# A change to a kernel

A Trainium2 kernel in raw Bass. Each change is traced through the code before it is run; then its result is given, and at the end why.

## The inputs

From the reference program:

~~~python
D_MODEL = 1024
BATCH = 1
SEQ = 256
DEPTH = 2
ROPE_THETA = 500000.0
EPS = 1e-6
NEG = -1e30
Q_BLOCK = 128
GROUP_WIDTH = D_MODEL // 4
D_MIX = 4 * GROUP_WIDTH
MLA_HEADS = 4
MLA_NOPE = 64
MLA_ROPE = 32
MLA_QK = MLA_NOPE + MLA_ROPE
MLA_V = GROUP_WIDTH // MLA_HEADS
MLA_Q_RANK = 256
MLA_KV_RANK = 128
CONV_WIDTH = 3
SG_CHUNK = 128
SG_GROUPS = 4
SG_GDIM = GROUP_WIDTH // SG_GROUPS
MOBA_HEADS = 4
MOBA_HD = GROUP_WIDTH // MOBA_HEADS
MOBA_ROT = MOBA_HD // 4
MOBA_BLOCK = 256
MOBA_TOPK = 3
SPLIT_SIZES = (
    MLA_Q_RANK, MLA_KV_RANK, MLA_ROPE, GROUP_WIDTH,
    GROUP_WIDTH, GROUP_WIDTH, GROUP_WIDTH, GROUP_WIDTH,
    GROUP_WIDTH, GROUP_WIDTH, GROUP_WIDTH,
    GROUP_WIDTH, GROUP_WIDTH, GROUP_WIDTH, GROUP_WIDTH,
)
D_IN = 3488
D_POOL = D_MODEL // 2
POOL_WINDOWS = (2, 4, 8, 16)
N_POOL_GROUPS = len(POOL_WINDOWS)
POOL_GROUP = D_POOL // N_POOL_GROUPS
D_ATTN = D_MODEL // 2
HEAD_DIM = 64
N_HEADS = D_ATTN // HEAD_DIM
D_IN_2 = D_POOL + 3 * D_ATTN
def setup_inputs(seed=0):
    out = dict(first_inputs(seed))
    for name, value in second_inputs(seed + 1).items():
        if name != "x":
            out[name + "_2"] = value
    return out
def setup_inputs(seed=0):
    import zlib
    import numpy as np
    out = dict(_drawn_inputs(seed))
    spreads = {}
    factors = {'mla_q_norm_g': 6.355,
     'mla_kv_norm_g': 3.014,
     'mla_q_g': 4.115,
     'mla_k_nope_g': 6.266,
     'mla_k_rope_g': 7.763,
     'sg_ln_b': 4.148,
     'moba_q_g': 5.501,
     'moba_k_g': 7.067}
    for name, (base, spread) in spreads.items():
        noise = np.random.default_rng([zlib.crc32(name.encode()), seed]).standard_normal(out[name].shape)
        drawn = base * np.exp(spread * noise) if base else spread * noise
        out[name] = __import__('jax').numpy.asarray(drawn.astype(out[name].dtype))
    for name, factor in factors.items():
        out[name] = (out[name] * factor).astype(out[name].dtype)
    return out
~~~

## The kernel

This version passes the check below. Parts that the changes do not touch are left out, as marked.

~~~python
from contextlib import ExitStack
import numpy as np
import concourse.bass as bass
from concourse import mybir
from concourse.alu_op_type import AluOpType as ALU
F32 = mybir.dt.float32
F32R = mybir.dt.float32r
I32 = mybir.dt.int32
ACT = mybir.ActivationFunctionType
AX = mybir.AxisListType.X
PART = 128
D = 1024
S = 256
TILES = S // PART
# ... lines 15 to 17 left out
DEPTH = 2
GW = D // 4
D_IN = 3488
# ... lines 21 to 24 left out
HEADS = 8
MLA_HEADS, MLA_QK, MLA_NOPE, MLA_ROPE = 4, 96, 64, 32
HD = 64
COLS = {}
_at = 0
for _name, _n in (("cq", 256), ("ckv", 128), ("kr", 32), ("g_a", GW), ("c_h", GW), ("c_b", GW), ("c_c", GW),
                  ("g_b", GW), ("sg_u", GW), ("sg_v", GW), ("g_c", GW), ("mq", GW), ("mk", GW), ("mv", GW),
                  ("g_d", GW)):
    COLS[_name] = (_at, _at + _n)
# ... lines 34 to 56 left out
N_CONST = _at
# ... lines 58 to 86 left out
    return c
RAW = 6
SPLIT = 3
KC = 4
NC = 512
def column_chunks(width, order=None):
    blocks = order or range(-(-width // NC))
# ... lines 94 to 100 stand in the diff
def swiglu_chunks(width):
    cols = column_chunks(width)
    up = []
    for j in range(0, len(cols), 2):
        up += [("g",) + cols[j], ("g",) + cols[j + 1], ("u",) + cols[j], ("u",) + cols[j + 1]]
    return up, [("d",) + c for c in row_chunks(width)]
FFN_UP, FFN_DOWN = swiglu_chunks(D_FF)
# ... lines 108 to 118 left out
def build(nc, A):
    ctx = ExitStack()
    with ctx:
        def sb(name, shape, dt=F32, stack=ctx):
            name = f"{name}_sb"
            return stack.enter_context(nc.sbuf_tensor(name, shape, dt))
        def sem(name):
            return ctx.enter_context(nc.semaphore(name))
# ... lines 127 to 134 left out
        con = sb("con", [PART, N_CONST])
        gain = sb("gain", [PART, N_GAIN])
        pos = sb("pos", [PART, TILES], I32)
# ... lines 138 to 145 left out
        P = sb("P", [PART, TILES, D_IN], stack=mixed)
# ... lines 147 to 185 left out
        ps = ctx.enter_context(nc.psum_tensor("ps", [PART, 8, NC], F32))
        acc = ps[:, 0:4, :].rearrange("p (a t) n -> p a t n", a=2)
        tp = ps[:, 4:8, :]
        raw_landed = [sem(f"raw_landed{i}") for i in range(RAW)]
        hi_ready = sem("hi_ready")
        lo_ready = sem("lo_ready")
        split_used = sem("split_used")
# ... lines 193 to 198 stand in the diff
        gain_ready = sem("gain_ready")
        angle_ready = sem("angle_ready")
        trig_ready = sem("trig_ready")
        xs_ready = sem("xs_ready")
        xt_ps = sem("xt_ps")
        xt_f = sem("xt_f")
        xt_hi = sem("xt_hi")
        xt_lo = sem("xt_lo")
        gates_ready = sem("gates_ready")
        cn_ready = sem("cn_ready")
        cT_ps = sem("cT_ps")
        cT_ready = sem("cT_ready")
        sgT_ps = sem("sgT_ps")
        sgT_ready = sem("sgT_ready")
        z_ready = sem("z_ready")
        vn_ready = sem("vn_ready")
        mqk_ready = sem("mqk_ready")
# ... lines 216 to 222 stand in the diff
        qT_ps = sem("qT_ps")
        qT_ready = sem("qT_ready")
        s_ps = sem("s_ps")
        s_masked = sem("s_masked")
        p_ready = sem("p_ready")
        pT_ps = sem("pT_ps")
        pT_ready = sem("pT_ready")
        o_ps = sem("o_ps")
        o_ready = sem("o_ready")
# ... lines 232 to 256 left out
        def C(name):
            a, b = CONST[name]
            return con[:, a:b]
# ... lines 260 to 271 left out
        def seg(name):
            a, b = COLS[name]
            return P[:, :, a:b]
# ... lines 275 to 277 left out
        sgT = y[:, :, 512:768].rearrange("p t (g n) -> p t g n", g=2)
# ... lines 279 to 283 left out
        kc = P[:, :, 0:384].rearrange("p t (h n) -> p t h n", h=MLA_HEADS)
# ... lines 285 to 305 left out
        def sync_program(sp):
            hybrid0 = {"in": rows(A["w_in"], 0), "out": rows(A["w_out"], 0)}
# ... lines 308 to 311 left out
            with sp.Fori(1, DEPTH) as l:
                sp_part(sp, HYBRID, {"in": rows(A["w_in"], l), "out": rows(A["w_out"], l)},
                        AT_HYBRID + len(HYBRID), len(HYBRID), l - 1)
            for m, at in ((0, AT_MIX0), (1, AT_MIX1)):
                sp_part(sp, MIXER, {"in": rows(A["w_in_2"], m), "out": rows(A["w_out_2"], m)}, at)
                if m == 0:
                    sp_part(sp, FFN, {"g": rows(A["ffn_wg_2"], 0), "u": rows(A["ffn_wu_2"], 0),
                                      "d": rows(A["ffn_wd_2"], 0)}, AT_FFN)
# ... lines 320 to 322 left out
            wg, wu, wd = (A[n].rearrange("a e k n -> (a e) k n") for n in ("moe_wg_2", "moe_wu_2", "moe_wd_2"))
# ... lines 324 to 332 left out
                sp.nop()
            for i in range(SPLIT):
                _, *shape = MOE[i]
                sp_chunk(sp, rows(wg, 0), AT_MOE, i, shape, len(MOE), n_jobs)
            sp.wait_ge(y_ready, 1)
            sp.dma_start(A["out"].rearrange("b (t p) d -> p (b t) d", p=PART), y[:, :, :]).then_inc(out_written, 16)
# ... lines 339 to 347 stand in the diff
                if name == "sg_b":
                    src = src.rearrange("l g t -> (l g) t")
# ... lines 350 to 355 stand in the diff
                    "a (c p) n -> p (a c) n", p=PART)).then_inc(small_landed, 16)
                pool.dma_start(w_ukv[:, :], A["mla_w_ukv"][bass.ds(l, 1), :, :].rearrange(
                    "a p n -> p (a n)")).then_inc(small_landed, 16)
                pool.dma_start(sgw[:, :, :], A["sg_w"][bass.ds(l, 1), :, :, :].rearrange(
                    "a g t s -> t (a g) s")).then_inc(small_landed, 16)
                for name, (a, b) in BCAST.items():
                    src = A[name]
# ... lines 363 to 366 left out
            for m in range(2):
                pool.wait_ge(layer_done, DEPTH + 2 * m)
                pool.dma_start(sgw[:, :, :], A["w_pool_2"][m].rearrange("g c e -> c g e")).then_inc(small_landed, 16)
            pool.wait_ge(layer_done, DEPTH + 3)
            pool.dma_start(w_rt[:, :, :], A["w_router_2"].rearrange("a (c p) e -> p (a c) e", p=PART)).then_inc(small_landed, 16)
            pool.dma_start(fin_g[:, :], A["final_norm_2"].rearrange("(a d) -> a d", a=1).to_broadcast(
# ... lines 373 to 375 left out
        def act_hi(act, chunks, c0, i, per=0, l=0):
            _, _, n, _, k = chunks[i % len(chunks)]
# ... lines 378 to 392 left out
        def act_exps(act, att, h, scales):
# ... lines 394 to 397 left out
            nc.scalar.activation(pr[:, r, 0:128], sm[:, r, 0:128], ACT.Exp, bias=negm[:, h, 0:1],
                                 scale=scales[h], accum_out=den[:, h, 0:1])
            nc.scalar.activation(pr[:, r, 128:384], sm[:, r, 128:384], ACT.Exp, bias=negm[:, h, 1:2],
                                 scale=scales[h], accum_out=den[:, h, 1:2]).then_inc(p_ready, 1)
        def act_heads(act, att, heads, scales):
            for h in heads:
                act.wait_ge(pT_ps, HEADS * att + h + 1)
                if h >= 1:
                    act.wait_ge(o_ps, HEADS * att + h)
                nc.scalar.activation(pT, tp[:, 2, 0:384], ACT.Copy).then_inc(pT_ready, 1)
                if h + 2 < HEADS:
                    act_exps(act, att, h + 2, scales)
        def copy_proj(act, g, width, used):
            n0 = (HYBRID_ORDER if width == D_IN else MIXER_ORDER)[g] * NC
            n = min(NC, width - n0)
# ... lines 413 to 418 stand in the diff
            for i in range(SPLIT):
                act_hi(act, HYBRID, AT_HYBRID, i)
            n_in = len(column_chunks(D_IN))
            with act.Fori(0, DEPTH) as l:
                act_hiT(act, (l, None), True)
                scales = [MLA_QK ** -0.5] * 4 + [HD ** -0.5] * 4
                for i in range(n_in):
# ... lines 426 to 434 stand in the diff
                            last = nc.scalar.activation(xs[:, t, 384:640].rearrange("p (h n) -> p h n", h=MLA_HEADS),
                                                        kv_ps[:, t, :, 0:64], ACT.Square)
                        last.then_inc(sq_ready, 1)
                        for t in range(TILES):
# ... lines 439 to 464 stand in the diff
                last.then_inc(gates_ready, 1)
                act_hiT(act, (None, 2 * l + 1), False)
                for i in range(n_in, len(HYBRID)):
                    act_hi(act, HYBRID, AT_HYBRID, i + SPLIT, len(HYBRID), l)
            def mixer(m, at, accr):
                act_hiT(act, (DEPTH + 3 * m, None), True)
                n_in = len(column_chunks(D_IN2))
                att, scales = DEPTH + m, [HD ** -0.5] * HEADS
                for i in range(n_in):
# ... lines 474 to 484 left out
                    if i == 5:
                        act_exps(act, att, 0, scales)
                        act_exps(act, att, 1, scales)
                    if i >= 6:
                        act_heads(act, att, (2 * i - 12, 2 * i - 11), scales)
                act.wait_ge(dT_ps, m + 1)
                nc.scalar.activation(T[:, :], ps[:, 0:2, :].rearrange("p b n -> p (b n)"), ACT.Copy).then_inc(dT_ready, 1)
                act_heads(act, att, range(4, HEADS), scales)
# ... lines 493 to 498 left out
            def swiglu(chunks, n_up, at, tiles, sgb, hib, ups, jobsn, per=0, l=0, ahead=False, between=None):
                for i in range(len(chunks)):
                    if i + SPLIT < len(chunks) or ahead:
                        act_hi(act, chunks, at, i + SPLIT, per, l)
                    if i < n_up and i % 4 == 2:
# ... lines 504 to 507 left out
                        nc.scalar.activation(sgb[:, 0:tiles, 0:n], acc[:, 0, 0:tiles, 0:n], ACT.Silu).then_inc(acc_free[0], 1)
# ... lines 509 to 531 left out
            with act.Fori(0, n_jobs) as j:
# ... lines 533 to 540 left out
                for n in range(2):
                    act.wait_ge(split_used, number(AT_MOE, len(MOE) - 1 + n, len(MOE), j))
                    nc.scalar.activation(yg[:, n * NC:(n + 1) * NC], acc[:, n, 0, :], ACT.Copy).then_inc(acc_free[n], 1)
        V = nc.vector
        def dve_lo(dve, chunks, c0, i, per=0, l=0):
            _, _, n, _, k = chunks[i % len(chunks)]
            for c in range(0, k, k // 2):
                dve.wait_ge(hi_ready, 2 * c0 + 2 * i + (2 if c else 1) + 2 * per * l)
                op = V.tensor_tensor(wlo[i % SPLIT][:, c:c + k // 2, 0:n], raw[i % RAW][:, c:c + k // 2, 0:n],
                                     whi[i % SPLIT][:, c:c + k // 2, 0:n], ALU.subtract)
            op.then_inc(lo_ready, 1)
        def rsqrt(dve, v, out, tmp):
# ... lines 553 to 559 stand in the diff
                V.scalar_tensor_tensor(out=tmp, in0=tmp, scalar=-0.5, in1=v, op0=ALU.mult, op1=ALU.mult)
                dve.drain()
                V.scalar_tensor_tensor(out=out, in0=tmp, scalar=1.5, in1=out, op0=ALU.add, op1=ALU.mult)
            dve.drain()
        def norm_rows(dve, src, width, out, acol=0):
            for t in range(TILES):
                V.tensor_tensor_reduce(out=out[:, t, :], in0=src[:, t, :], in1=src[:, t, :], scale=1.0 / width,
# ... lines 567 to 585 left out
        def dve_masked(dve, att, h, mask, scales):
# ... lines 587 to 590 left out
            V.tensor_tensor(sm[:, r, :], tp[:, r, 0:384], mask, ALU.add)
# ... lines 592 to 595 left out
            V.tensor_scalar(negm[:, h, :], negm[:, h, :], -scales[h], None, ALU.mult).then_inc(s_masked, 1)
        def dve_heads(dve, att, heads, mask, scales, at_col):
            for h in heads:
                if h + 2 < HEADS:
                    dve_masked(dve, att, h + 2, mask, scales)
                dve.wait_ge(p_ready, HEADS * att + h + 1)
                V.reciprocal(rden[:, h, :], den[:, h, :])
                dve.drain()
                dve.wait_ge(o_ps, HEADS * att + h + 1)
                src = tp[:, 3, 0:2 * HD].rearrange("p (t n) -> p t n", t=TILES)
                at = at_col(h)
                V.tensor_tensor(y[:, :, at:at + HD], src, rden[:, h, :].unsqueeze(2).to_broadcast([PART, TILES, HD]),
                                ALU.mult).then_inc(o_ready, 1)
# ... lines 609 to 621 left out
        def add_out(dve, chunks, n_in, c0, accr, free0, per=0, l=0, last_part=False):
            for i in range(n_in, len(chunks)):
                if not last_part or i + SPLIT < len(chunks):
                    dve_lo(dve, chunks, c0, i + SPLIT, per, l)
                if i % 2:
# ... lines 627 to 629 left out
                    V.tensor_tensor(x[:, :, n0:n0 + NC], x[:, :, n0:n0 + NC], acc[:, g % 2, :, :],
                                    ALU.add).then_inc(acc_free[g % 2], 1)
            dve.drain()
        def latents(dve, l):
            dve.wait_ge(acc_free[0], 5 * l + 1)
            V.tensor_tensor(xs[:, :, 0:416], P[:, :, 0:416], P[:, :, 0:416], ALU.mult)
# ... lines 636 to 644 left out
            V.tensor_tensor(seg("cq"), seg("cq"), rs[:, 0:2].unsqueeze(2).to_broadcast([PART, TILES, 256]), ALU.mult)
            V.tensor_tensor(seg("ckv"), seg("ckv"), rs[:, 2:4].unsqueeze(2).to_broadcast([PART, TILES, 128]),
                            ALU.mult).then_inc(cn_ready, 1)
        def shared_k(dve, l):
            dve.wait_ge(small_landed, 16 * N_SMALL * (l + 1))
            kr = seg("kr")
# ... lines 651 to 656 left out
        def latents_T(dve, l):
            dve.wait_ge(cT_ps, l + 1)
            a_q, a_kv = GAIN_AT["mla_q_norm_g"][0], GAIN_AT["mla_kv_norm_g"][0]
            V.tensor_tensor(cT[:, 0:2, :], tp[:, 0, :].rearrange("p (c n) -> p c n", c=2),
                            gain[:, bass.ds(a_q + l * 2, 2)].unsqueeze(2).to_broadcast([PART, 2, S]), ALU.mult)
            V.tensor_scalar(cT[:, 2, :], tp[:, 1, 0:S], gain[:, bass.ds(a_kv + l, 1)], None,
                            ALU.mult).then_inc(cT_ready, 1)
        mqk = P[:, :, COLS["mq"][0]:COLS["mk"][1]]
        mqk4 = mqk.rearrange("p t (h n) -> p t h n", h=8)
        def block_stats(dve, l):
            dve.wait_ge(acc_free[1], 4 * l + 1)
            dve.wait_ge(acc_free[0], 5 * l + 2)
# ... lines 669 to 676 left out
        def block_qk(dve, l):
# ... lines 678 to 685 left out
            dve.sem_inc(mqk_ready, 1)
        def heads_qk(dve, l):
            dve.wait_ge(sq_ready, l + 1)
            V.tensor_reduce(stat[:, 24:32].rearrange("p (t h) -> p t h", t=TILES),
                            xs[:, :, 0:384].rearrange("p t (h n) -> p t h n", h=4), AX, ALU.add)
            V.tensor_reduce(stat[:, 32:40].rearrange("p (t h) -> p t h", t=TILES),
                            xs[:, :, 384:640].rearrange("p t (h n) -> p t h n", h=4), AX, ALU.add)
            dve.drain()
            V.tensor_scalar(stat[:, 24:32], stat[:, 24:32], 1.0 / MLA_QK, EPS, ALU.mult, ALU.add)
            V.tensor_scalar(stat[:, 32:40], stat[:, 32:40], 1.0 / MLA_NOPE, EPS, ALU.mult, ALU.add)
            dve.drain()
            rsqrt(dve, stat[:, 24:40], rs[:, 24:40], rs_tmp[:, 0:16])
            kv_ps = tp[:, 0:2, :].rearrange("p t (h n) -> p t h n", h=MLA_HEADS)
            dve.wait_ge(v_ready, l + 1)
            V.tensor_tensor(qn, tp[:, 2:4, 0:384].rearrange("p t (h n) -> p t h n", h=4),
                            rs[:, 24:32].rearrange("p (t h) -> p t h", t=TILES).unsqueeze(3)
                            .to_broadcast([PART, TILES, 4, MLA_QK]), ALU.mult)
            V.tensor_tensor(kc[:, :, :, 0:64], kv_ps[:, :, :, 0:64],
                            rs[:, 32:40].rearrange("p (t h) -> p t h", t=TILES).unsqueeze(3)
                            .to_broadcast([PART, TILES, 4, 64]), ALU.mult)
            V.tensor_copy(kc[:, :, :, 64:96], seg("kr").unsqueeze(2).to_broadcast([PART, TILES, 4, 32]))
            dve.drain()
        def heads_rope(dve, l):
            V.tensor_tensor(qn, qn, B("mla_q_g").unsqueeze(1).unsqueeze(1)
                            .to_broadcast([PART, TILES, 4, MLA_QK]), ALU.mult)
            V.tensor_tensor(kc[:, :, :, 0:64], kc[:, :, :, 0:64], B("mla_k_nope_g").unsqueeze(1).unsqueeze(1)
                            .to_broadcast([PART, TILES, 4, 64]), ALU.mult)
# ... lines 713 to 723 stand in the diff
            dve.drain()
            V.tensor_tensor(sgv, sgv, stat[:, 22:24].unsqueeze(2).to_broadcast([PART, TILES, GW]), ALU.add)
            dve.drain()
            V.tensor_tensor(sq, sgv, sgv, ALU.mult)
            dve.drain()
            V.tensor_reduce(stat[:, 22:24], sq, AX, ALU.add)
            dve.drain()
            V.tensor_scalar(stat[:, 22:24], stat[:, 22:24], 1.0 / GW, EPS, ALU.mult, ALU.add)
            dve.drain()
            rsqrt(dve, stat[:, 22:24], rs[:, 22:24], rs_tmp[:, 0:2])
            V.tensor_tensor(sgv, sgv, rs[:, 22:24].unsqueeze(2).to_broadcast([PART, TILES, GW]), ALU.mult)
            dve.drain()
            V.tensor_tensor(sgv, sgv, B("sg_ln_g").unsqueeze(1).to_broadcast([PART, TILES, GW]), ALU.mult)
            dve.drain()
            V.tensor_tensor(sgv, sgv, B("sg_ln_b").unsqueeze(1).to_broadcast([PART, TILES, GW]),
                            ALU.add).then_inc(vn_ready, 1)
        def hybrid_in(dve, l):
            scales = [MLA_QK ** -0.5] * 4 + [HD ** -0.5] * 4
            mask = C("causal")
            def at_col(h):
                return h * HD if h < 4 else 768 + (h - 4) * HD
            for i in range(len(column_chunks(D_IN))):
                dve_lo(dve, HYBRID, AT_HYBRID, i + SPLIT, len(HYBRID), l)
                if i == 1:
# ... lines 748 to 776 stand in the diff
            wof = [cw[:, j:j + 1, :].to_broadcast([PART, TILES, GW]) for j in range(3)]
            t_a = T[:, 0:512].rearrange("p (t n) -> p t n", t=TILES)
            V.tensor_tensor(ob, seg("c_h"), wof[2], ALU.mult)
            V.tensor_tensor(t_a, ps[:, 2, :].rearrange("p (t n) -> p t n", t=TILES), wof[1], ALU.mult)
            dve.drain()
            V.tensor_tensor(ob, ob, t_a, ALU.add)
            dve.drain()
            V.tensor_tensor(t_a, ps[:, 3, :].rearrange("p (t n) -> p t n", t=TILES), wof[0], ALU.mult)
            dve.drain()
            V.tensor_tensor(ob, ob, t_a, ALU.add)
            dve.wait_ge(mix_ps, l + 1)
            oc = y[:, :, 512:768]
            a_b = GAIN_AT["sg_b"][0]
            for t in range(TILES):
# ... lines 791 to 807 stand in the diff
            for _ in range(3):
                m = float(2.0 ** (np.floor(np.log2(rest)) - 7))
                parts.append(float(np.floor(rest / m) * m))
                rest -= parts[-1]
            parts.append(float(np.float32(rest)))
            ang = T[:, 0:64].rearrange("p (a t n) -> p a t n", a=2, t=TILES)
            turns = T[:, 64:96].rearrange("p (t n) -> p t n", t=TILES)
            posf = T[:, 96:98]
            V.tensor_copy(posf, pos[:, :])
# ... lines 817 to 838 left out
            dve.wait_ge(x_landed, 16)
# ... lines 840 to 843 left out
            with dve.Fori(0, DEPTH) as l:
# ... lines 845 to 850 left out
                dve.sem_inc(layer_done, 1)
            def mixer(m, at, accr):
# ... lines 853 to 856 left out
                att, mask, scales = DEPTH + m, C("dilated"), [HD ** -0.5] * HEADS
                def at_col(h):
                    return 512 + h * HD
                for i in range(n_in):
                    dve_lo(dve, MIXER, at, i + SPLIT)
                    if i == 5:
                        dve_masked(dve, att, 0, mask, scales)
                        dve_masked(dve, att, 1, mask, scales)
                    if i >= 6:
                        dve_heads(dve, att, (2 * i - 12, 2 * i - 11), mask, scales, at_col)
                dve_heads(dve, att, (4, 5), mask, scales, at_col)
                dve.wait_ge(z_ps, m + 1)
                for t in range(TILES):
                    V.tensor_copy(y[:, t, 0:512], ps[:, 2 + t, :])
# ... lines 871 to 874 left out
                dve_heads(dve, att, (6, 7), mask, scales, at_col)
# ... lines 876 to 881 left out
                dve.sem_inc(layer_done, 1)
            def swiglu(chunks, n_up, at, tiles, sgb, actb, hib, lob, ups, free0, jobsn, per=0, l=0, ahead=False, between=None):
                for i in range(len(chunks)):
                    if i + SPLIT < len(chunks) or ahead:
                        dve_lo(dve, chunks, at, i + SPLIT, per, l)
                    if i < n_up and i % 4 == 3:
# ... lines 888 to 890 left out
                        dve.wait_ge(acc_free[0], free0 + j + 1)
# ... lines 892 to 909 left out
            for n in range(2):
                V.tensor_tensor(x[:, :, n * NC:(n + 1) * NC], x[:, :, n * NC:(n + 1) * NC], acc[:, n, :, :],
                                ALU.add).then_inc(acc_free[n], 1)
            dve.drain()
            dve.sem_inc(layer_done, 1)
# ... lines 915 to 925 left out
            V.tensor_copy(lg[:, :, :], ps[:, 0, 0:16].rearrange("p (t e) -> p t e", t=TILES))
# ... lines 927 to 956 left out
            V.tensor_scalar(rank[:, :, :], ps[:, 1, 0:16].rearrange("p (t e) -> p t e", t=TILES), 1.0, None, ALU.add)
            V.tensor_scalar(over[:, :], ps[:, 1, 16:24], float(PART), None, ALU.is_gt)
# ... lines 959 to 1017 left out
        mm = nc.tensor.matmul
        def pe_chunk(pe, chunk, c0, i, banks, lhs, tiles, first, last, per=0, l=0):
            _, _, n, k0, k = chunk
            pe.wait_ge(lo_ready, number(c0, i + 1, per, l))
            for t in range(tiles):
                for c in range(k):
                    hi, lo = lhs(k0 + c, t)
                    out = banks[:, t, 0:n]
                    mm(out, lo, whi[i % SPLIT][:, c, 0:n], start=first and c == 0, stop=False)
                    mm(out, hi, wlo[i % SPLIT][:, c, 0:n], start=False, stop=False)
                    op = mm(out, hi, whi[i % SPLIT][:, c, 0:n], start=False, stop=last and c == k - 1)
# ... lines 1029 to 1032 left out
        def pe_linear(pe, chunks, i0, i1, c0, free, per=0, l=0, between=None):
            for i in range(i0, i1):
                g = i // 2
                if i % 2 == 0:
                    v = free(g)
                    if v is not None:
                        pe.wait_ge(acc_free[g % 2], v)
# ... lines 1040 to 1050 left out
        def pe_scores(pe, att, h, qk):
            if h >= 2:
                pe.wait_ge(s_masked, HEADS * att + h - 1)
            q, k = qk(h)
            mm(tp[:, h % 2, 0:128], q[:, 0:128], k[:, 0:128], start=True, stop=True)
            mm(tp[:, h % 2, 128:384], q[:, 128:256], k[:, :], start=True, stop=True).then_inc(s_ps, 1)
        def pe_heads(pe, att, heads, qk, v):
            for h in heads:
                pe.wait_ge(p_ready, HEADS * att + h + 1)
                if h >= 1:
                    pe.wait_ge(pT_ready, HEADS * att + h)
                for b in range(3):
                    op = nc.tensor.transpose(tp[:, 2, 128 * b:128 * b + 128], pr[:, h % 2, 128 * b:128 * b + 128],
                                             ident)
                op.then_inc(pT_ps, 1)
                if h + 2 < HEADS:
                    pe_scores(pe, att, h + 2, qk)
                pe.wait_ge(pT_ready, HEADS * att + h + 1)
                if h >= 1:
                    pe.wait_ge(o_ready, HEADS * att + h)
                mm(tp[:, 3, 0:HD], pT[:, 0:128], v(h, 0), start=True, stop=True)
# ... lines 1072 to 1078 stand in the diff
            n_in = len(column_chunks(D_IN))
            with pe.Fori(0, DEPTH) as l:
                pe_T(pe, 2 * l)
                pe.wait_ge(xt_lo, 4 * l + 2)
                def free(g):
                    if g < 2:
                        return (5 if g == 0 else 4) * l
                    return g // 2 + (5 if g % 2 == 0 else 4) * l
                def qk(h):
# ... lines 1088 to 1091 left out
                def v(h, t):
                    return (va if h < 4 else seg("mv"))[:, t, (h % 4) * HD:(h % 4 + 1) * HD]
                def between(i):
                    if i == 3:
                        pe.wait_ge(cn_ready, l + 1)
                        for c in range(3):
                            for t in range(TILES):
                                op = nc.tensor.transpose(
# ... lines 1100 to 1106 stand in the diff
                            for c in range(2):
                                mm(tp[:, 2 + t, 0:384], cT[:, c, t * PART:(t + 1) * PART], w_uq[:, c, :],
# ... lines 1109 to 1115 stand in the diff
                                for t in range(TILES):
                                    op = nc.tensor.transpose(
# ... lines 1118 to 1124 stand in the diff
                            for c in range(2):
                                for t in range(TILES):
                                    a = COLS[name][0] + c * PART
                                    op = nc.tensor.transpose(ps[:, bank, c * S + t * PART:c * S + (t + 1) * PART],
                                                             P[:, t, a:a + PART], ident)
                            op.then_inc(qT_ps, 1)
# ... lines 1131 to 1144 stand in the diff
                    mm(ps[:, 2 + j, 0:GW], shift[:, 2 * j, :], z[:, 0, :], start=True, stop=True)
# ... lines 1146 to 1159 stand in the diff
            def mixer(m, at, free0, free1):
                nT = 2 * DEPTH + 3 * m
                pe_T(pe, nT)
                pe.wait_ge(xt_lo, 2 * nT + 2)
                def free(g):
                    return (free1 if g % 2 else free0) + g // 2
                n_in = len(column_chunks(D_IN2))
                def qk(h):
                    b = (h % 2) * HD
                    return QT[b:b + HD, h // 2, :], KTr[b:b + HD, h // 2, :]
                def v(h, t):
                    return P[:, t, 1536 + h * HD:1536 + (h + 1) * HD]
                def between(i):
                    if i == 4:
                        pe.wait_ge(acc_free[0], free0 + 1)
                        pe.wait_ge(acc_free[1], free1 + 1)
                        for src, bank in ((512, 4), (1024, 6)):
                            for c in range(4):
                                for t in range(TILES):
                                    op = nc.tensor.transpose(
                                        ps[:, bank + c // 2, (c % 2) * S + t * PART:(c % 2) * S + (t + 1) * PART],
                                        P[:, t, src + c * PART:src + (c + 1) * PART], ident)
                            op.then_inc(qT_ps, 1)
                    if i == 5:
                        pe.wait_ge(qT_ready, 4 * DEPTH + 2 * m + 2)
                        pe_scores(pe, DEPTH + m, 0, qk)
                        pe_scores(pe, DEPTH + m, 1, qk)
                        pe.wait_ge(acc_free[0], free0 + 2)
                    if i >= 6:
                        pe_heads(pe, DEPTH + m, (2 * i - 12, 2 * i - 11), qk, v)
                pe_linear(pe, MIXER, 0, n_in, at, free, between=between)
                pe.wait_ge(acc_free[1], free1 + 2)
                for g in range(4):
                    o = (g % 2) * S
                    mm(ps[:, g // 2, o:o + PART], P[:, 0, g * PART:(g + 1) * PART], poolm[:, g, 0, :],
                       start=True, stop=True)
                    mm(ps[:, g // 2, o + PART:o + S], P[:, 0, g * PART:(g + 1) * PART], poolm[:, g, 1, :],
                       start=True, stop=False)
                    op = mm(ps[:, g // 2, o + PART:o + S], P[:, 1, g * PART:(g + 1) * PART], poolm[:, g, 2, :],
                            start=False, stop=True)
                op.then_inc(dT_ps, 1)
                pe_heads(pe, DEPTH + m, (4, 5), qk, v)
# ... lines 1202 to 1204 left out
                for t in range(TILES):
                    for g in range(4):
                        op = mm(ps[:, 2 + t, g * PART:(g + 1) * PART], dT[:, g, t * PART:(t + 1) * PART], sgw[:, g, :],
                                start=True, stop=True)
                op.then_inc(z_ps, 1)
                pe_heads(pe, DEPTH + m, (6, 7), qk, v)
# ... lines 1211 to 1213 left out
            def swiglu(chunks, n_up, at, tiles, actb, hib, lob, ups, free0, free1, jobsn, per=0, l=0, between=None,
# ... lines 1215 to 1220 left out
                for i in range(len(chunks)):
                    if i < n_up:
                        g = i // 2 % 2
                        if i % 4 == 0:
                            pe.wait_ge(acc_free[0], free0 + i // 4)
                        elif i == 2:
                            pe.wait_ge(acc_free[1], free1)
# ... lines 1228 to 1230 left out
                    else:
                        kq, n = (i - n_up) // 2, (i - n_up) % 2
                        if kq == 0 and n == 0:
                            pe.wait_ge(acc_free[0], free0 + n_up // 4)
# ... lines 1235 to 1262 left out
            for t in range(TILES):
                for c in range(KT):
                    op = mm(ps[:, 0, t * 8:(t + 1) * 8], xT[:, c, t * PART:(t + 1) * PART], w_rt[:, c, :],
# ... lines 1266 to 1268 left out
            mm(ps[:, 1, 0:8], C("before"), sel[:, 0, :], start=True, stop=True)
            mm(ps[:, 1, 8:16], C("ones"), sel[:, 0, :], start=True, stop=False)
            mm(ps[:, 1, 8:16], C("before"), sel[:, 1, :], start=False, stop=True)
            mm(ps[:, 1, 16:24], C("ones"), sel[:, 0, :], start=True, stop=False)
            mm(ps[:, 1, 16:24], C("ones"), sel[:, 1, :], start=False, stop=True).then_inc(cnt_ps, 1)
            pe.wait_ge(jobs_ready, 1)
            n_jobs = pe.value_load(jobs[0:1, 2 * EXPERTS:2 * EXPERTS + 1], min_val=EXPERTS, max_val=2 * EXPERTS)
            def gather(job):
                pe.wait_ge(pick_ready, job + 1)
                for c in range(KT):
                    for t in range(TILES):
                        op = mm(tp[:, c // 4, (c % 4) * PART:(c % 4 + 1) * PART], xs[:, t, c * PART:(c + 1) * PART],
# ... lines 1281 to 1283 left out
            with pe.Fori(0, n_jobs) as j:
# ... lines 1285 to 1296 left out
                pe.wait_ge(acc_free[1], 15 + j + 1)
                for t in range(TILES):
                    for n in range(2):
                        op = mm(tp[:, 2 * t + n, :], backT[:, t, :], yg[:, n * NC:(n + 1) * NC], start=True, stop=True)
                op.then_inc(scat_ps, 1)
        with nc.Block() as block:
            @block.sync
            def _(sp):
# ... lines 1305 to 1318 stand in the diff
                tensor_program(pe)
_INS = ["x", "positions", "norm_g", "w_in", "mla_q_norm_g", "mla_w_uq", "mla_kv_norm_g", "mla_w_ukv", "mla_q_g",
        "mla_k_nope_g", "mla_k_rope_g", "conv_w", "sg_ln_g", "sg_ln_b", "sg_w", "sg_b", "moba_q_g", "moba_k_g",
        "w_out", "norm_mix_2", "w_in_2", "w_pool_2", "pool_scale_2", "attn_gain_2", "w_out_2", "norm_ffn_2",
        "ffn_wg_2", "ffn_wu_2", "ffn_wd_2", "w_router_2", "moe_wg_2", "moe_wu_2", "moe_wd_2", "final_norm_2"]
def kernel(**inputs):
# ... lines 1325 to 1328 left out
    for name in _INS:
        a = np.ascontiguousarray(inputs[name])
        arrays[name] = a
        aps[name] = nc.dram_tensor(name, a.shape, mybir.dt.from_np(a.dtype), kind="ExternalInput").ap()
    arrays["consts"] = shape_constants()
    aps["consts"] = nc.dram_tensor("consts", arrays["consts"].shape, F32, kind="ExternalInput").ap()
    aps["out"] = nc.dram_tensor("out", (1, S, D), F32, kind="ExternalOutput").ap()
# ... lines 1336 to 1338 left out
~~~

## The check

Each version is built for the chip and then run in the instruction-level simulator with its race detector on. The run must end, and the outputs must be finite and agree with the reference within bounds. A version can fail by a data race, a semaphore race, a deadlock, NaN or inf, wrong values, a read of memory that it has not written, or a refusal by the build. The simulator fills memory that was never written with NaN and refuses most reads of bytes that still belong to an earlier tile. The race detector takes semaphore waits and drains, with what follows from them, as order. Queue order serves between TensorE's matmuls and transposes, except in the row-tile case below; on another engine it does not order a compute instruction's write after an earlier compute instruction's read, whatever the distance. It also counts as data races, when nothing orders them, two engines on one PSUM bank and 32-partition quadrant, reads included; two matmuls from different row tiles of one tiling mode into one bank and quadrant; and two Pool instructions in which different Q7 cores both read or both write the same 16 partitions, the cores being counted from each operand's start partition. A wait on an engine's compute instruction covers its earlier compute instructions. Most reads of SBUF or PSUM bytes last written under another tensor's name are refused, padding included.

## Change 1, to the kernel above

~~~diff
--- before.py
+++ after.py
@@ -94,7 +94,7 @@
     return [(b * NC, min(NC, width - b * NC), k, KC) for b in blocks for k in range(0, KT, KC)]
 def row_chunks(rows):
     return [(n, NC, k, min(KC, rows // PART - k)) for k in range(0, rows // PART, KC) for n in (0, NC)]
-HYBRID_ORDER = (0, 4, 5, 6, 1, 2, 3)
+HYBRID_ORDER = (0, 4, 5, 6, 3, 1, 2)
 MIXER_ORDER = (1, 2, 3, 0)
 HYBRID = [("in",) + c for c in column_chunks(D_IN, HYBRID_ORDER)] + [("out",) + c for c in column_chunks(D)]
 MIXER = [("in",) + c for c in column_chunks(D_IN2, MIXER_ORDER)] + [("out",) + c for c in column_chunks(D)]
@@ -193,6 +193,7 @@
         acc_free = [sem(f"acc_free{i}") for i in range(2)]
         const_landed = sem("const_landed")
         rows_landed = sem("rows_landed")
+        pos_landed = sem("pos_landed")
         x_landed = sem("x_landed")
         small_landed = sem("small_landed")
         gain_ps = sem("gain_ps")
@@ -216,7 +217,6 @@
         qkv_ps = sem("qkv_ps")
         conv_ps = sem("conv_ps")
         mix_ps = sem("mix_ps")
-        sq_free = sem("sq_free")
         sq_ready = sem("sq_ready")
         v_ready = sem("v_ready")
         qk_ready = sem("qk_ready")
@@ -339,9 +339,6 @@
             sp.wait_ge(out_written, 16)
         N_SMALL = 11
         def pool_program(pool):
-            pool.dma_start(con[:, :], A["consts"]).then_inc(const_landed, 16)
-            pool.dma_start(pos[:, :], A["positions"].rearrange("b (t p) -> p (b t)", p=PART),
-                           allow_slow_non_contiguous=True).then_inc(const_landed, 16)
             for name, n_l, n in GAIN_ROWS:
                 a = GAIN_AT[name][0]
                 src = A[name]
@@ -350,6 +347,8 @@
                 else:
                     src = src.rearrange("l (c p) -> (l c) p", p=PART)
                 pool.dma_start(raw[RAW - 1][a:a + n_l * n, 0, 0:PART], src).then_inc(rows_landed, 16)
+            pool.dma_start(pos[:, :], A["positions"].rearrange("b (t p) -> p (b t)", p=PART),
+                           allow_slow_non_contiguous=True).then_inc(pos_landed, 16)
             with pool.Fori(0, DEPTH) as l:
                 pool.wait_ge(layer_done, l)
                 pool.dma_start(w_uq[:, :, :], A["mla_w_uq"][bass.ds(l, 1), :, :].rearrange(
@@ -413,6 +412,8 @@
             act.wait_ge(split_used, used)
             nc.scalar.activation(P[:, :, n0:n0 + n], acc[:, g % 2, :, 0:n], ACT.Copy).then_inc(acc_free[g % 2], 1)
         def scalar_program(act):
+            act.dma_start(x[:, :, :], A["x"].rearrange("b (t p) d -> p (b t) d", p=PART)).then_inc(x_landed, 16)
+            act.dma_start(con[:, :], A["consts"]).then_inc(const_landed, 16)
             act.wait_ge(angle_ready, 1)
             nc.scalar.activation(trig[:, :, :, :], T[:, 0:64].rearrange("p (a t n) -> p a t n", a=2, t=TILES),
                                  ACT.Sin).then_inc(trig_ready, 1)
@@ -426,9 +427,8 @@
                     act_hi(act, HYBRID, AT_HYBRID, i + SPLIT, len(HYBRID), l)
                     if i % 2:
                         copy_proj(act, i // 2, D_IN, number(AT_HYBRID, i + 1, len(HYBRID), l))
-                    if i == 5:
+                    if i == 4:
                         act.wait_ge(qkv_ps, l + 1)
-                        act.wait_ge(sq_free, l + 1)
                         nc.scalar.activation(xs[:, :, 0:384], tp[:, 2:4, 0:384], ACT.Square)
                         kv_ps = tp[:, 0:2, :].rearrange("p t (h n) -> p t h n", h=MLA_HEADS)
                         for t in range(TILES):
@@ -439,26 +439,25 @@
                             last = nc.scalar.activation(va[:, t, :].rearrange("p (h n) -> p h n", h=MLA_HEADS),
                                                         kv_ps[:, t, :, 64:128], ACT.Copy)
                         last.then_inc(v_ready, 1)
-                    if i == 8:
+                    if i == 6:
                         act.wait_ge(qT_ps, 4 * l + 1)
                         nc.scalar.activation(QT[0:96, 0:4, :], tp[0:96, 0:2, :].rearrange("p b (c n) -> p (b c) n", c=2),
                                              ACT.Copy).then_inc(qT_ready, 1)
                         act.wait_ge(qT_ps, 4 * l + 2)
                         nc.scalar.activation(KTr[0:96, 0:4, :], tp[0:96, 2:4, :].rearrange("p b (c n) -> p (b c) n", c=2),
                                              ACT.Copy).then_inc(qT_ready, 1)
-                    if i == 9:
+                    if i == 8:
                         act.wait_ge(qT_ps, 4 * l + 3)
                         nc.scalar.activation(QT[:, 4:6, :], tp[:, 0, :].rearrange("p (c n) -> p c n", c=2),
                                              ACT.Copy).then_inc(qT_ready, 1)
                         act.wait_ge(qT_ps, 4 * l + 4)
                         nc.scalar.activation(KTr[:, 4:6, :], tp[:, 1, :].rearrange("p (c n) -> p c n", c=2),
                                              ACT.Copy).then_inc(qT_ready, 1)
-                    if i == 10:
+                    if i == 9:
                         act_exps(act, l, 0, scales)
                         act_exps(act, l, 1, scales)
-                    if i >= 11:
-                        act_heads(act, l, (2 * i - 22, 2 * i - 21), scales)
-                act_heads(act, l, (6, 7), scales)
+                    if i >= 10:
+                        act_heads(act, l, (2 * i - 20, 2 * i - 19), scales)
                 act.drain()
                 for name in ("g_a", "g_b", "g_c", "g_d"):
                     last = nc.scalar.activation(seg(name), seg(name), ACT.Silu)
@@ -553,7 +552,7 @@
             V.tensor_scalar(out.bitcast(I32), v.bitcast(I32), 1, None, ALU.logical_shift_right)
             dve.drain()
             V.tensor_scalar(out.bitcast(I32), out.bitcast(I32), -1.0, float(0x5f3759df), ALU.mult, ALU.add)
-            for _ in range(4):
+            for _ in range(3):
                 dve.drain()
                 V.tensor_tensor(tmp, out, out, ALU.mult)
                 dve.drain()
@@ -713,11 +712,9 @@
             dve.drain()
             rope(dve, qn[:, :, :, 64:80], qn[:, :, :, 80:96], qn[:, :, :, 64:80], qn[:, :, :, 80:96], 4, 16, 1)
             dve.sem_inc(qk_ready, 1)
-        def conv_gate_inputs(dve, l):
-            dve.wait_ge(acc_free[1], 4 * l + 3)
-            dve.wait_ge(acc_free[0], 5 * l + 4)
+        def gate_v(dve, l):
+            dve.wait_ge(acc_free[0], 5 * l + 3)
             sgv, sq = seg("sg_v"), y[:, :, 256:512]
-            V.tensor_tensor(seg("c_h"), seg("c_h"), seg("c_c"), ALU.mult).then_inc(z_ready, 1)
             V.tensor_reduce(stat[:, 22:24], sgv, AX, ALU.add)
             dve.drain()
             V.tensor_scalar(stat[:, 22:24], stat[:, 22:24], -1.0 / GW, None, ALU.mult)
@@ -748,29 +745,35 @@
                     latents(dve, l)
                 if i == 2:
                     shared_k(dve, l)
+                if i == 3:
+                    latents_T(dve, l)
                 if i == 4:
-                    latents_T(dve, l)
+                    heads_qk(dve, l)
                 if i == 5:
+                    heads_rope(dve, l)
+                if i == 6:
                     block_stats(dve, l)
-                    dve.drain()
-                    dve.sem_inc(sq_free, 1)
-                if i == 6:
-                    heads_qk(dve, l)
                 if i == 7:
-                    heads_rope(dve, l)
-                if i == 8:
                     block_qk(dve, l)
-                if i == 10:
+                if i == 9:
                     dve.wait_ge(sgT_ps, l + 1)
                     V.tensor_tensor(sgT, tp[:, 2, :].rearrange("p (t g n) -> p t g n", t=2, g=2),
                                     C("upto").unsqueeze(1).unsqueeze(1).to_broadcast([PART, 2, 2, 128]),
                                     ALU.mult).then_inc(sgT_ready, 1)
                     dve_masked(dve, l, 0, mask, scales)
                     dve_masked(dve, l, 1, mask, scales)
-                if i >= 11:
-                    dve_heads(dve, l, (2 * i - 22, 2 * i - 21), mask, scales, at_col)
-            conv_gate_inputs(dve, l)
-            dve_heads(dve, l, (6, 7), mask, scales, at_col)
+                if i >= 10:
+                    dve_heads(dve, l, (2 * i - 20, 2 * i - 19), mask, scales, at_col)
+                if i == 11:
+                    gate_v(dve, l)
+            dve.wait_ge(acc_free[1], 4 * l + 3)
+            dve.wait_ge(acc_free[0], 5 * l + 4)
+            V.tensor_tensor(seg("c_h"), seg("c_h"), seg("c_c"), ALU.mult).then_inc(z_ready, 1)
+            dve.wait_ge(gates_ready, l + 1)
+            V.tensor_tensor(y[:, :, 0:256], y[:, :, 0:256], seg("g_a"), ALU.mult)
+            V.tensor_tensor(y[:, :, 768:1024], y[:, :, 768:1024], seg("g_d"), ALU.mult)
+            V.tensor_tensor(seg("c_b"), seg("c_b"), seg("g_b"), ALU.mult)
+            V.tensor_tensor(seg("sg_u"), seg("sg_u"), seg("g_c"), ALU.mult)
             dve.wait_ge(conv_ps, l + 1)
             ob = y[:, :, 256:512]
             cw = B("conv_w").rearrange("p (w c) -> p w c", w=3)
@@ -791,17 +794,13 @@
                 V.tensor_tensor(oc[:, t, :].rearrange("p (g n) -> p g n", g=4),
                                 ps[:, 0, t * 256:(t + 1) * 256].rearrange("p (g n) -> p g n", g=4),
                                 gain[:, bass.ds(a_b + l * 4, 4)].unsqueeze(2).to_broadcast([PART, 4, 64]), ALU.add)
-            dve.wait_ge(gates_ready, l + 1)
-            V.tensor_tensor(seg("c_b"), seg("c_b"), seg("g_b"), ALU.mult)
-            V.tensor_tensor(seg("sg_u"), seg("sg_u"), seg("g_c"), ALU.mult)
-            V.tensor_tensor(y[:, :, 0:256], y[:, :, 0:256], seg("g_a"), ALU.mult)
-            V.tensor_tensor(y[:, :, 768:1024], y[:, :, 768:1024], seg("g_d"), ALU.mult)
             dve.drain()
             V.tensor_tensor(ob, ob, seg("c_b"), ALU.mult)
             V.tensor_tensor(oc, oc, seg("sg_u"), ALU.mult).then_inc(xs_ready, 1)
         def vector_program(dve):
             dve.wait_ge(gain_ps, 1)
             V.tensor_copy(gain[:, :], tp[:, 0, 0:N_GAIN]).then_inc(gain_ready, 1)
+            dve.wait_ge(pos_landed, 16)
             two_pi = 2 * np.pi
             parts = []
             rest = two_pi
@@ -1072,7 +1071,7 @@
                 mm(tp[:, 3, HD:2 * HD], pT[:, 128:256], v(h, 0), start=True, stop=False)
                 mm(tp[:, 3, HD:2 * HD], pT[:, 256:384], v(h, 1), start=False, stop=True).then_inc(o_ps, 1)
         def tensor_program(pe):
-            pe.wait_ge(const_landed, 32)
+            pe.wait_ge(const_landed, 16)
             pe.wait_ge(rows_landed, 16 * len(GAIN_ROWS))
             nc.tensor.transpose(tp[:, 0, 0:N_GAIN], g_rows, ident[0:N_GAIN, 0:N_GAIN]).then_inc(gain_ps, 1)
             pe.wait_ge(gain_ready, 1)
@@ -1100,7 +1099,7 @@
                                     tp[:, c // 2, (c % 2) * S + t * PART:(c % 2) * S + (t + 1) * PART],
                                     P[:, t, c * PART:(c + 1) * PART], ident)
                         op.then_inc(cT_ps, 1)
-                    if i == 5:
+                    if i == 4:
                         pe.wait_ge(small_landed, 16 * N_SMALL * (l + 1))
                         pe.wait_ge(cT_ready, l + 1)
                         for t in range(TILES):
@@ -1109,7 +1108,7 @@
                                    start=c == 0, stop=c == 1)
                             op = mm(tp[:, t, :], cT[:, 2, t * PART:(t + 1) * PART], w_ukv[:, :], start=True, stop=True)
                         op.then_inc(qkv_ps, 1)
-                    if i == 8:
+                    if i == 6:
                         pe.wait_ge(qk_ready, l + 1)
                         for src, bank in ((qn, 4), (kc, 6)):
                             for h in range(4):
@@ -1118,7 +1117,7 @@
                                         ps[0:96, bank + h // 2, (h % 2) * S + t * PART:(h % 2) * S + (t + 1) * PART],
                                         src[:, t, h, :], ident)
                             op.then_inc(qT_ps, 1)
-                    if i == 9:
+                    if i == 8:
                         pe.wait_ge(mqk_ready, l + 1)
                         pe.wait_ge(qT_ready, 4 * l + 2)
                         for name, bank in (("mq", 4), ("mk", 5)):
@@ -1131,14 +1130,22 @@
                         for g in range(4):
                             op = nc.tensor.transpose(tp[:, 2, g * 128:(g + 1) * 128], sgw[:, g, :], ident)
                         op.then_inc(sgT_ps, 1)
-                    if i == 10:
+                    if i == 9:
                         pe.wait_ge(qT_ready, 4 * l + 4)
                         pe_scores(pe, l, 0, qk)
                         pe_scores(pe, l, 1, qk)
                         pe.wait_ge(sgT_ready, l + 1)
-                    if i >= 11:
-                        pe_heads(pe, l, (2 * i - 22, 2 * i - 21), qk, v)
+                    if i >= 10:
+                        pe_heads(pe, l, (2 * i - 20, 2 * i - 19), qk, v)
                 pe_linear(pe, HYBRID, 0, n_in, AT_HYBRID, free, len(HYBRID), l, between)
+                pe.wait_ge(vn_ready, l + 1)
+                pe.wait_ge(acc_free[0], 5 * l + 4)
+                for t in range(TILES):
+                    for g in range(4):
+                        a = COLS["sg_v"][0] + g * 64
+                        op = mm(ps[:, 0, t * 256 + g * 64:t * 256 + g * 64 + 64], sgT[:, g // 2, g % 2, :],
+                                P[:, t, a:a + 64], start=True, stop=True)
+                op.then_inc(mix_ps, 1)
                 pe.wait_ge(z_ready, l + 1)
                 z = seg("c_h")
                 for j in range(2):
@@ -1146,14 +1153,6 @@
                     mm(ps[:, 2 + j, GW:2 * GW], shift[:, 2 * j, :], z[:, 1, :], start=True, stop=False)
                     op = mm(ps[:, 2 + j, GW:2 * GW], shift[:, 2 * j + 1, :], z[:, 0, :], start=False, stop=True)
                 op.then_inc(conv_ps, 1)
-                pe_heads(pe, l, (6, 7), qk, v)
-                pe.wait_ge(vn_ready, l + 1)
-                for t in range(TILES):
-                    for g in range(4):
-                        a = COLS["sg_v"][0] + g * 64
-                        op = mm(ps[:, 0, t * 256 + g * 64:t * 256 + g * 64 + 64], sgT[:, g // 2, g % 2, :],
-                                P[:, t, a:a + 64], start=True, stop=True)
-                op.then_inc(mix_ps, 1)
                 pe_T(pe, 2 * l + 1)
                 pe.wait_ge(xt_lo, 4 * l + 4)
                 pe_linear(pe, HYBRID, n_in, len(HYBRID), AT_HYBRID, free, len(HYBRID), l)
@@ -1305,14 +1304,12 @@
                 sync_program(sp)
             @block.gpsimd
             def _(pool):
-                pool.dma_start(x[:, :, :], A["x"].rearrange("b (t p) d -> p (b t) d", p=PART)).then_inc(x_landed, 16)
                 pool_program(pool)
             @block.scalar
             def _(act):
                 scalar_program(act)
             @block.vector
             def _(dve):
-                dve.wait_ge(const_landed, 32)
                 vector_program(dve)
             @block.tensor
             def _(pe):
~~~

### Trace

1. The hunks in order.
- `HYBRID_ORDER` becomes (0, 4, 5, 6, 3, 1, 2): the order of P's 512-column blocks through acc.
- `pos_landed` added, `sq_free` removed.
- Pool: the con load goes, and the pos load moves after the gain rows and signals `pos_landed`.
- ACT: DMAs of x and con at its start.
- ACT trips: square/V copy 5→4, first QT/KTr 8→6, second 9→8, exps 10→9, heads from 10 instead of 11.
- `rsqrt`: 4 Newton rounds become 3.
- `conv_gate_inputs` becomes `gate_v`: sg_v only, waiting for `acc_free[0]` at 5l+3.
- DVE trips: latents_T 3, heads_qk 4, heads_rope 5, block_stats 6, block_qk 7, masks 9, heads 10 to 13, gate_v 11. The c_h product and the four gate products follow the loop at once.
- The old gate products and their wait go; a `pos_landed` wait is added.
- PE: `const_landed` 16, between() trips moved, mix before conv, heads 6 and 7 inside the loop.
- Block: the Pool load of x and DVE's `const_landed` wait are removed.

2. Block order. From `COLS`: sg_v is 1952-2208, mq 2464-2720, mk 2720-2976, mv 2976-3232, c_h 672-928, c_c 1184-1440. Groups now hold g0=block 0, g1=4, g2=5, g3=6, g4=3, g5=1, g6=2. `copy_proj` indexes the same tuple. sg_v needs g1 and g4. Even groups signal `acc_free[0]`: g0, g2 and g4 give 5l+3. That wait names g4's copy and covers ACT's earlier g1 copy. mq/mk need g1 and g2, and `block_stats` waits for 4l+1 and 5l+2. mv needs g2 and g3; PE has waited `free(5)` = 2+4l before heads 4 and 5 run at trip 12. c_h and c_c need g5 and g6, named by 4l+3 and 5l+4. The map is sound.

3. Startup. Does DVE read con or pos too early? DVE first waits `gain_ps`; PE increments it after `pe.wait_ge(const_landed, 16)`, which matches one con DMA. `dve.wait_ge(pos_landed, 16)` stands before `V.tensor_copy(posf, pos[:, :])`. x still has `x_landed` at 16. ACT may issue these HWDGE DMAs, and neither casts. Closed for the printed uses.

4. Removal of `sq_free`. Can ACT's squares overwrite xs while `latents` uses it? ACT waits `qkv_ps`; PE increments that after `cT_ready`, from `latents_T` on DVE trip 3, later than `latents` on trip 1. That is an order. `block_stats` now runs after `heads_qk`, which waits `sq_ready`, reads xs and drains. The definition of qn and the body of `block_stats` are left out, so an overlap of qn with that scratch cannot be judged. The drain removed after `block_stats` also depends on its left-out tail.

5. Early trips for deadlock. PE chunk 3 needs DVE's split of trip 0. `between(3)` needs cn_ready from trip 1. DVE trip 3 gives `cT_ready`, `between(4)` gives `qkv_ps`, ACT trip 4 gives `sq_ready` and `v_ready`, DVE trips 4 and 5 give `qk_ready`, and `between(6)` gives `qT_ps` 4l+1 and 4l+2. ACT copies at trip 6. Each producer is at or before its consumer's trip.

The call position of between() is left out. In the passing version trip 10 had PE wait `sgT_ready`, DVE split chunk 13 first, and ACT's conversion of 13 wait for chunk 10. The new trip 9 has the same relation with 12 and 9, so the relation itself is preserved.

6. PSUM banks in the moved trips. `between(4)` writes tp 0 and 1 after DVE read them (`cT_ready`). `between(6)` overwrites all four tp banks after DVE's reads, and DVE had waited `v_ready` for ACT's reads. The first QT copy reads banks 4 and 5 while PE writes 6 and 7, which are different banks. `between(8)` waits `qT_ready` 4l+2 before touching them. `between(9)` waits 4l+4 before scores, and `sgT_ready` before tp bank 2 is reused. Closed.

7. Head counts. Trips 10, 11, 12 and 13 take (0,1), (2,3), (4,5) and (6,7) on all three engines. With `n_in` = 14 all eight are covered, and the removed tail calls leave none missing.

8. `gate_v` at trip 11. sq is y columns 256:512; heads write 0:256 and 768:1024, and sgT is 512:768. Drains separate each dependent pair. `vn_ready` sits on the final add. The mix waits `vn_ready` and `acc_free[0]` at 5l+4, so bank 0 is free. Conv uses banks 2 and 3 after `z_ready`, which DVE sends after seeing 4l+3. Closed.

9. c_h after its product: is `V.tensor_tensor(ob, seg("c_h"), wof[2], ALU.mult)` ordered after it without a drain? DVE waits `conv_ps`; PE sends that after waiting `z_ready`, attached to the product. The chain closes it.

10. The gate products on y. In the passing version they stood after the convolution's drains. The last trip, 13, now ends inside `dve_heads` with h = 7: at = 768 + 3*64 = 960, and `V.tensor_tensor(y[:, :, at:at + HD], ...).then_inc(o_ready, 1)` writes y columns 960:1024. No drain follows in that loop; its last `dve.drain()` stands before this write. Trip 13 runs no `gate_v`.

Next come waits on `acc_free`, the c_h product, `dve.wait_ge(gates_ready, l + 1)`, the y[0:256] product, and then `V.tensor_tensor(y[:, :, 768:1024], y[:, :, 768:1024], seg("g_d"), ALU.mult)`. This reads and rewrites columns 960:1024.

11. Does some wait order those two? The chain must pass through `o_ready` = 8l+8 or a later DVE increment.
- PE waits `o_ready` at `HEADS * att + h`, for h = 7 only 8l+7, which is head 6's write.
- ACT reaches the gates after `pT_ps` 8l+8 and `o_ps` 8l+7. Neither follows DVE's head-7 write: `pT_ps` for head 7 comes before its o matmuls, and DVE waits `o_ps` 8l+8 before writing.
- The `acc_free` waits concern copies of g5 and g6, which wait only on `split_used`.
- `z_ready` would cover the head-7 write, but its return, `conv_ps`, is awaited after the y products.

Thus `gates_ready` can be met while head 7's write is unfinished. `act.drain()` drains ACT alone.

12. Does DVE's queue supply the order? The Trainium skill's VectorE page says the per-op pipeline flush does not make a same-engine read-after-write safe. It does report that one intervening op cleared the measured stale read. The check takes semaphore waits and drains as order, and the later instruction also writes the bytes. The intervening products are neither waits on head 7 nor drains. Heads 0 to 3 and 4 to 6 are safe, since later heads drain after them. The gap is columns 960:1024, in layer 0 already.

13. Remaining: three Newton rounds from the 0x5f3759df guess take about 3.4% error through 2e-3 and 5e-6 to fp32 rounding, so values hold. `ob` and `oc` are followed by a drain before c_b and sg_u products are read. Closed.

14. The fault met first is the undrained pair on y columns 960:1024, present on every schedule since no chain links the two instructions. No certain deadlock, wrong wait count or value fault stands before it. The forecast is a data race on DVE between head 7's output write and the g_d product.

Verdict before the run: it fails with a data race (chance of passing: 8 in 100).

### Result

The version failed with a data race.

~~~text
RaceCondition: Single-core race (core 0)
READ(xs_sb) without proper synchronization with prior op WRITE(xs_sb) which is DVE instruction #217, but this READ is only synchronized with DVE instructions through #216.
Prior Instruction I-2522 : DVE TensorTensor wait:S[o_ps]>=R[DVE_tmp_2490] out=[dt.float32@xs_sb_set+960:[[2048, 128], [1024, 2], [1, 64]]] in=[dt.float32@ps_set+3584:[[4096, 128], [1, 128]], dt.float32@rden_sb_set+14:[[16, 128], [1, 2], [0, 64]]] op=AluOpType.mult  update:S[o_ready]++1
Current Instruction I-2532 : DVE TensorTensor out=[dt.float32@xs_sb_set+768:[[2048, 128], [1024, 2], [1, 256]]] in=[dt.float32@xs_sb_set+768:[[2048, 128], [1024, 2], [1, 256]], dt.float32@P_sb_set+3232:[[6976, 128], [3488, 2], [1, 256]]] op=AluOpType.mult 
~~~

## Trying a fix

Steps 10 and 11 found it: prior I-2522 is head 7's write, xs_sb+960 with rden_sb+14, DVE instruction #217; current I-2532 is the g_d product, reading xs_sb+768 for 256 columns, synchronized only through #216. A DVE drain between them is required; placed after the wait, it covers both y products.

~~~diff
--- before.py
+++ after.py
@@ -771,4 +771,5 @@
             V.tensor_tensor(seg("c_h"), seg("c_h"), seg("c_c"), ALU.mult).then_inc(z_ready, 1)
             dve.wait_ge(gates_ready, l + 1)
+            dve.drain()
             V.tensor_tensor(y[:, :, 0:256], y[:, :, 0:256], seg("g_a"), ALU.mult)
             V.tensor_tensor(y[:, :, 768:1024], y[:, :, 768:1024], seg("g_d"), ALU.mult)
~~~

The drain completes head 7's write before either y product issues, in both layers. It waits on no other engine, so it adds no deadlock or semaphore count. The later c_b and sg_u readers still have their own drain, and xs_ready follows all products. The remaining risk is a fault hidden behind this one, in left-out scratch overlaps in the second layer or after it; a pass is expected. Chance of passing: 88 in 100.

The patched version passed the check.

The pass confirms that the drain orders head 7's write before both y products; the patched version was not run on a chip. It cures the fault and keeps the change. Only the g_d product needs that order: the drain also holds the y[0:256] product behind head 7's write and the c_h product, so that overlap is given up. The try called a drain required, but it is not the only means: with the g_d product placed below the `conv_ps` wait, the chain through `z_ready` would cover head 7's write as well. That version was not run. No run tested the other hunks alone.

## Why change 1 failed

The deciding rule is the check's: it takes waits and drains as order, and queue position on the Vector engine does not stand in for them. In the passing kernel the gate products stood after the convolution's `dve.drain()` calls, which covered head 7's write. The Trainium skill's VectorE page says a same-engine read-after-write needs a semaphore, yet reports that one intervening DVE op removed the stale read. Two intervene here, so a chip would likely be unharmed; not run.

The trace in hindsight. The forecast before the run was right, and steps 10 and 11 decided it. Step 4 rested on the left-out body of `block_stats` and definition of `qn`, and step 5 on the left-out call position of `between`. The patched version keeps those trips and lacks `sq_free`, so its pass settles both doubts for this check, as well as the head counts and three Newton rounds. No second fault showed.

To carry over. When a consumer on the Vector engine is moved up to just behind its producer, check that a drain, or a wait whose chain includes the last producer and not only the one before it, still stands between them.
